# A change to a kernel

A Trainium2 kernel in Tile. Each change is traced through the code before it is run; then its result is given, and at the end why.

## The inputs

From the reference program:

~~~python
D_MODEL = 1024
BATCH = 1
SEQ = 256
DEPTH = 1
GDN_HEADS = 8
GDN_DK = 128
GDN_DV = 128
GDN_CONV = 4
GDN_CHUNK = 64
MLA_HEADS = 8
MLA_Q_RANK = 384
MLA_KV_RANK = 256
MLA_NOPE = 128
MLA_ROPE = 64
MLA_V = 128
ROPE_THETA = 10000.0
Q_BLOCK = 128
D_FF = 2816
FFN_CONV = 3
EPS = 1e-6
SPLIT_SIZES = (
    3 * GDN_HEADS * GDN_DK if GDN_DK == GDN_DV else 2 * GDN_HEADS * GDN_DK + GDN_HEADS * GDN_DV,
    GDN_HEADS * GDN_DV,
    GDN_HEADS,
    GDN_HEADS,
    MLA_Q_RANK,
    MLA_KV_RANK,
    MLA_ROPE,
    D_MODEL,
    D_MODEL,
)
D_IN = sum(SPLIT_SIZES)
SSD_EXPAND = 2
SSD_D_INNER = SSD_EXPAND * D_MODEL
SSD_HEAD_DIM = 64
SSD_N_HEADS = SSD_D_INNER // SSD_HEAD_DIM
SSD_N_GROUPS = 4
SSD_D_STATE = 128
SSD_CONV = 4
SSD_CHUNK = 128
SSD_CONV_DIM = SSD_D_INNER + 2 * SSD_N_GROUPS * SSD_D_STATE
ATT_HEAD_DIM = 64
ATT_N_HEADS = D_MODEL // ATT_HEAD_DIM
ATT_N_KV = 4
ATT_WINDOW = 128
ATT_BLOCK = 128
ATT_SCALE = ATT_HEAD_DIM ** -0.5
ROPE_THETA_2 = 500000.0
def setup_inputs(seed=0):
    out = dict(first_inputs(seed))
    for name, value in second_inputs(seed + 1).items():
        if name != "x":
            out[name + "_2"] = value
    return out
def setup_inputs(seed=0):
    import zlib
    import numpy as np
    out = dict(_drawn_inputs(seed))
    spreads = {}
    factors = {'mla_q_norm_g': 5.277,
     'mla_kv_norm_g': 2.962,
     'conv_b_2': 3.19,
     'ssd_norm_g_2': 3.843,
     'q_norm_g_2': 7.802,
     'k_norm_g_2': 8.0,
     'sinks_2': 52.976,
     'norm2_g_2': 2.867,
     'b_router_group_2': 7.979,
     'b_router_expert_2': 5.308}
    for name, (base, spread) in spreads.items():
        noise = np.random.default_rng([zlib.crc32(name.encode()), seed]).standard_normal(out[name].shape)
        drawn = base * np.exp(spread * noise) if base else spread * noise
        out[name] = __import__('jax').numpy.asarray(drawn.astype(out[name].dtype))
    for name, factor in factors.items():
        out[name] = (out[name] * factor).astype(out[name].dtype)
    return out
~~~

## The kernel

This version passes the check below. Parts that the changes do not touch are left out, as marked.

~~~python
import math
from contextlib import ExitStack, contextmanager
import numpy as np
import concourse.bass as bass
import concourse.tile as tile
from concourse import mybir
from concourse._compat import with_exitstack
F = mybir.dt.float32
R = mybir.dt.float32r
I32 = mybir.dt.int32
AF = mybir.ActivationFunctionType
OP = mybir.AluOpType
AX = mybir.AxisListType
PSUM = bass.MemoryType.PSUM
EPS = 1e-6
BIG = -float(2.0 ** 100)
MAGIC = float(0x5F3759DF)
def _consts():
    p = np.arange(128)
    f32 = np.float32
    parts = {}
    parts["ident"] = np.eye(128, dtype=f32)
# ... lines 23 to 30 left out
    for s in (1, 2, 4, 8, 16, 32, 64):
        j, i = p[:, None], p[None, :]
        lev.append(((i // (2 * s) == j // (2 * s)) & (i % (2 * s) >= s) & (j % (2 * s) < s)).astype(f32))
    parts["lev"] = np.concatenate(lev, axis=1)
    perm = np.zeros((128, 128), f32)
    perm[(p // 64) * 64 + (p % 64 + 32) % 64, p] = 1.0
# ... lines 37 to 42 left out
    parts["invf"] = np.tile(invf[None, :], (128, 1))
    parts["iota"] = np.tile(np.arange(32, dtype=f32)[None, :], (128, 1))
# ... lines 45 to 47 left out
    parts["iota64"] = np.tile(np.arange(64, dtype=f32)[None, :], (128, 1))
    parts["sel"] = ((p[:, None] % 32 == np.arange(32)[None, :]) & (p[:, None] < 64)).astype(f32)
    parts["desc"] = np.tile((8 - np.arange(8, dtype=f32))[None, :], (128, 1))
    return parts
_C = _consts()
_SETS = {
# ... lines 54 to 57 left out
_CARR = {s: np.ascontiguousarray(np.concatenate([_C[k] for k in ks], axis=1)) for s, ks in _SETS.items()}
PLAN1 = "G0 P1 L0 M0 A0 M1 A1 P2 ob0 G1 M2 A2 ob1 M3 A3 oa0 P3 G2 ob2 gb0 gb1 gb2 gb3 ob3 oa1 G3 cb0 ga0 ga1 ga2 ga3 oa2 oa3"
def pair(t, j):
    return t[:, 2 * j:2 * j + 2, :].rearrange("p a b -> p (a b)")
class Kern:
    def __init__(self, ctx, tc, aps, dbg=None):
        self.ctx, self.tc, self.nc, self.a = ctx, tc, tc.nc, aps
        self.dbg = dbg or {}
        self.flip = 0
    def pools(self):
        tc, e = self.tc, self.ctx.enter_context
        self.cst = e(tc.tile_pool(name="cst", bufs=1))
        self.tp = e(tc.tile_pool(name="tp", bufs=1))
        self.wp = e(tc.tile_pool(name="wp", bufs=1))
    def phase(self, es, name, n512, banks):
        e, tc = es.enter_context, self.tc
        self.ph = e(tc.tile_pool(name=name, bufs=1))
        self.ps = e(tc.tile_pool(name=name + "ps", bufs=1, space=PSUM))
        self.n512, self.banks = n512, banks
    def streams(self, *names):
        at = self.tc.cur_priority
        self.rank = {n: at + 20000 * i for i, n in enumerate(names)}
        self.tc.cur_priority = at + 20000 * len(names)
    @contextmanager
    def on(self, name):
        tc = self.tc
        keep, tc.cur_priority = tc.cur_priority, self.rank[name]
        yield
        self.rank[name], tc.cur_priority = tc.cur_priority, keep
    def T(self, w, name, dt=F):
        if w > 256:
            return self.ph.tile([128, 512], dt, name=name, tag="t512", bufs=self.n512)[:, :w]
        c, b = next((c, b) for c, b in ((32, 26), (128, 5), (256, 4)) if w <= c)
        return self.tp.tile([128, c], dt, name=name, tag=f"t{c}", bufs=b)[:, :w]
    def G(self, tag, bufs, name=None, dt=F):
        return self.ph.tile([128, 512], dt, name=name or tag, tag=tag, bufs=bufs)[:, :]
    def U8(self, name, dt=F):
        return self.tp.tile([128, 8, 256], dt, name=name, tag="u8", bufs=7)
    def bank(self, name="sm"):
        return self.ps.tile([128, 512], F, name=name, tag=name, bufs=self.banks[name])
    def consts(self, key, pool):
        n = _CARR[key].shape[1]
        t = pool.tile([128, n], F, name=key)
        self.nc.sync.dma_start(t, self.a[key])
        at = 0
        for k in _SETS[key]:
            w = _C[k].shape[1]
            self.c[k] = t[:, at:at + w]
            at += w
    def dump(self, key, ap, sl=None):
        if key in self.dbg:
            d = self.dbg[key]
            self.nc.sync.dma_start(d if sl is None else sl(d), ap)
    def rsqrt(self, v, n, name="rs"):
        nc = self.nc
        y, t = self.T(n, name), self.T(n, name + "t")
        nc.vector.tensor_scalar(y.bitcast(I32), v.bitcast(I32), -0.5, MAGIC, op0=OP.mult, op1=OP.add)
        for _ in range(3):
            nc.vector.scalar_tensor_tensor(t, y, -0.5, y, op0=OP.mult, op1=OP.mult)
            nc.vector.tensor_tensor(t, t, v, op=OP.mult)
            nc.vector.scalar_tensor_tensor(y, t, 1.5, y, op0=OP.add, op1=OP.mult)
        return y
    def rstd(self, ssq, n, scale, eps=EPS, name="rs"):
        v = self.T(n, name + "v")
        self.nc.vector.tensor_scalar(v, ssq, scale, eps, op0=OP.mult, op1=OP.add)
        return self.rsqrt(v, n, name)
    def softplus(self, x, n):
        nc = self.nc
        m, e, s, s2, p = (self.T(n, "sp" + c) for c in "mesqp")
        nc.vector.scalar_tensor_tensor(m, x, -1.0, x, op0=OP.mult, op1=OP.max)
        nc.scalar.activation(e, m, AF.Exp, scale=-1.0)
        nc.vector.tensor_scalar(s, e, 2.0, None, op0=OP.add)
        nc.vector.reciprocal(s, s)
# ... lines 131 to 139 left out
    NRAW, NHL = 4, 3
    def fetch(self, src, a, b):
        n = a * b
        raw = self.wp.tile([128, 2048], F, name="raw", tag="raw", bufs=self.NRAW)
        raw = raw[:, :n].rearrange("p (a b) -> p a b", a=a)
        self.nc.sync.dma_start(raw, src)
        return raw
    def parts(self, w):
        nc = self.nc
        _, a, b = w.shape
        out = []
        for nm in ("whi", "wlo"):
            t = self.wp.tile([128, 1024], R, name=nm, tag=nm, bufs=self.NHL)
            out.append(t[:, :a * b].rearrange("p (a b) -> p a b", a=a))
        nc.scalar.activation(out[0], w, AF.Copy)
        nc.vector.tensor_tensor(out[1], w, out[0].bitcast(F), op=OP.subtract)
        return out
    def parts4(self, w):
        nc = self.nc
        _, a, b, c = w.shape
        out = []
        for nm in ("whi", "wlo"):
            t = self.wp.tile([128, 1024], R, name=nm, tag=nm, bufs=self.NHL)
            out.append(t[:, :a * b * c].rearrange("p (a b c) -> p a b c", a=a, b=b))
        nc.scalar.activation(out[0], w, AF.Copy)
        nc.vector.tensor_tensor(out[1], w, out[0].bitcast(F), op=OP.subtract)
        return [t.rearrange("p a b c -> p a (b c)") for t in out]
    def split(self, src, hi, lo, scale=None):
        nc = self.nc
        if scale is None:
            nc.scalar.activation(hi, src, AF.Copy)
            nc.vector.tensor_tensor(lo, src, hi.bitcast(F), op=OP.subtract)
        else:
            nc.scalar.activation(hi, src, AF.Copy, scale=scale)
            nc.vector.scalar_tensor_tensor(lo, src, scale, hi.bitcast(F), op0=OP.mult, op1=OP.subtract)
    def mm3(self, out, a, b, first, last):
        mm = self.nc.tensor.matmul
        mm(out, a[0], b[0], start=first, stop=False)
        mm(out, a[0], b[1], start=False, stop=False)
        mm(out, a[1], b[0], start=False, stop=last)
    def feat(self, out, w, x, m=128):
        nk = w[0].shape[1]
        for k in range(nk):
            self.mm3(out, (w[0][:, k, :], w[1][:, k, :]), (x[0][:, k, :], x[1][:, k, :]), k == 0, k == nk - 1)
    def feat2(self, w, x, name="mm"):
        p = self.bank(name)
        for j in range(2):
            self.feat(p[:, j * 256:j * 256 + 256], self.parts(w[:, :, j * 128:j * 128 + 128]), x)
        return p
    def setup(self):
        nc, a = self.nc, self.a
        self.c = {}
        self.consts("consts", self.cst)
        with self.tc.tile_pool(name="c0", bufs=1) as c0:
            self.consts("consts0", c0)
            def rcopy(key):
                t = self.cst.tile([128, self.c[key].shape[1]], R, name=key + "r")
                nc.scalar.activation(t, self.c[key], AF.Copy)
                return t
            self.identr, self.negtr, self.negcr, self.negpr, self.selr = (
                rcopy(k) for k in ("ident", "negt", "negc", "negp", "sel"))
        def rows(name, items):
            t = self.T(128, name)
            at, off = 0, {}
            for key, ap, n in items:
                nc.sync.dma_start(t[at:at + n, :], ap)
                off[key] = at
                at += n
            pt = self.bank()
            nc.tensor.transpose(pt[:, :at], t[:at, :], self.c["ident"][:at, :at])
            o = self.cst.tile([128, 128], F, name=name + "T")
            nc.vector.tensor_copy(o[:, :at], pt[:, :at])
            return {k: o[:, off[k]:off[k] + n] for k, _, n in items}
        r = lambda ap: ap.rearrange("a (n p) -> (a n) p", p=128)
        self.v = {}
        self.v |= rows("va", [("qkvw", a["conv_qkv_w"][0].rearrange("k (n p) -> (k n) p", p=128), 96),
                              ("g1", r(a["norm_mix_g"]), 8), ("gq", r(a["mla_q_norm_g"]), 3),
                              ("gkv", r(a["mla_kv_norm_g"]), 2), ("gdn", r(a["gdn_norm_g"]), 1)])
        fw = a["conv_ffn_w"][0].rearrange("k (n p) -> k n p", p=128)
        self.v |= rows("vb", [("fw0", fw[0], 44), ("fw1", fw[1], 44), ("gf", r(a["norm_ffn_g"]), 8),
                              ("g3", r(a["norm1_g_2"]), 8), ("g4", r(a["norm2_g_2"]), 8)])
        self.v |= rows("vc", [("fw2", fw[2], 44), ("gs", r(a["ssd_norm_g_2"]), 16)])
        self.v |= rows("vd", [("xw", a["conv_w_2"][0].rearrange("k (n p) -> (k n) p", p=128), 96),
                              ("xb", r(a["conv_b_2"]), 24)])
        half = [self.v["qkvw"], self.v["fw0"][:, :22], self.v["fw1"][:, :22], self.v["fw2"][:, :22],
                self.v["xw"], self.v["xb"], self.v["gdn"]]
        for h in half:
            nc.vector.tensor_scalar(h, h, 0.5, None, op0=OP.mult)
        def brow(key, n):
            t = self.cst.tile([128, n], F, name="b_" + key)
            s = a[key]
            nc.sync.dma_start(t, bass.AP(tensor=s.tensor, offset=s.offset, ap=[[0, 128], [1, n]]))
            return t
        self.b = {k: brow(k, n) for k, n in (
            ("gdn_a_log", 8), ("gdn_dt_bias", 8), ("a_log_2", 32), ("dt_bias_2", 32), ("d_skip_2", 32),
            ("sinks_2", 16), ("b_router_group_2", 8), ("b_router_expert_2", 64), ("q_norm_g_2", 64),
            ("k_norm_g_2", 64))}
    def load_x(self):
        x = self.U8("x").rearrange("p (t a) b -> p t (a b)", t=2)
        self.nc.sync.dma_start(x, self.a["x"][0].rearrange("(t p) d -> p t d", p=128))
        return x
    def load_x4(self):
        out = []
        for i in range(4):
            t = self.T(512, "x4")
            self.nc.sync.dma_start(t, self.a["x"][0][(i // 2) * 128:(i // 2) * 128 + 128, (i % 2) * 512:(i % 2) * 512 + 512])
            out.append(t)
        return out
    def quarters(self, x):
        return x if isinstance(x, list) else [x[:, i // 2, (i % 2) * 512:(i % 2) * 512 + 512] for i in range(4)]
    def row_rstd(self, x, name):
        nc = self.nc
        q4, ssq = self.T(4, name + "q4"), self.T(2, name + "q")
        for i in range(4):
            junk = self.T(512, "junk")
            nc.scalar.activation(junk, self.quarters(x)[i], AF.Square, accum_out=q4[:, i:i + 1])
        nc.vector.tensor_tensor(ssq, q4[:, 0:4:2], q4[:, 1:4:2], op=OP.add)
        return self.rstd(ssq, 2, 1.0 / 1024, name=name)
    def norm_t(self, x, g, name):
        nc = self.nc
        rs = self.row_rstd(x, name)
        hi, lo = self.U8(name + "hi", R), self.U8(name + "lo", R)
        for half in range(2):
            xs = []
            for t in range(2):
                y = self.T(512, name + "x")
                nc.vector.tensor_scalar(y, self.quarters(x)[2 * t + half], rs[:, t:t + 1], None, op0=OP.mult)
                xs.append(y)
            for j in range(2):
                p = self.bank()
                for d in range(2):
                    for t in range(2):
                        nc.tensor.transpose(p[:, d * 256 + t * 128:d * 256 + t * 128 + 128],
                                            xs[t][:, (2 * j + d) * 128:(2 * j + d + 1) * 128], self.c["ident"])
                for d in range(2):
                    k = 4 * half + 2 * j + d
                    self.split(p[:, d * 256:d * 256 + 256], hi[:, k, :], lo[:, k, :], scale=g[:, k:k + 1])
        return hi, lo
    def conv2(self, p, out, taps, bias=None):
        nc = self.nc
        for i in range(2):
            o = slice(i * 256, i * 256 + 256)
            if bias is None:
                nc.scalar.activation(out[:, o], p[:, o], AF.Copy, scale=taps[i][0])
            else:
                nc.scalar.activation(out[:, o], p[:, o], AF.Identity, scale=taps[i][0], bias=bias[i])
        for i in range(2):
            for s, w in enumerate(taps[i][1:], 1):
                nc.vector.scalar_tensor_tensor(out[:, i * 256 + s:i * 256 + 256], p[:, i * 256:i * 256 + 256 - s], w,
                                               out[:, i * 256 + s:i * 256 + 256], op0=OP.mult, op1=OP.add)
    def silu_half(self, y, n, out=None):
        nc = self.nc
        t = self.T(n, "th")
        nc.scalar.activation(t, y, AF.Tanh)
        nc.vector.scalar_tensor_tensor(out if out is not None else y, t, 1.0, y, op0=OP.add, op1=OP.mult)
    def gdn_scalars(self, h):
# ... lines 296 to 308 left out
        bt = self.gs.tile([128, 2, 8], F, name="beta")
        nc.scalar.activation(bt, ptv[:, :, 8:16], AF.Tanh, scale=0.5)
        nc.vector.tensor_scalar(bt, bt, 0.5, 0.5, op0=OP.mult, op1=OP.add)
        sp = self.softplus(x.rearrange("p t h -> p (t h)"), 16)
        ea = self.T(8, "ea")
        nc.scalar.activation(ea, self.b["gdn_a_log"], AF.Exp)
        gl = self.gs.tile([128, 2, 8], F, name="glog")
# ... lines 316 to 321 left out
        gc = self.gs.tile([128, 2, 8], F, name="gcum")
        ng = self.gs.tile([128, 2, 8], F, name="ngcum")
        eg = self.gs.tile([128, 2, 8], F, name="eg")
        kd = self.gs.tile([128, 2, 8], F, name="kd")
# ... lines 326 to 330 left out
        nc.scalar.activation(kd, kd, AF.Exp)
        self.gd = dict(beta=bt, glog=gl, ng=ng, eg=eg, kd=kd)
        self.dump("glog", gl)
        self.dump("beta", bt)
    def gdn_proj(self, h, g):
# ... lines 336 to 338 left out
        for i in range(4):
            p = self.feat2(self.fetch(win[:, :, i * 1024 + g * 256:i * 1024 + g * 256 + 256], 8, 256), h)
            y = self.G("pr", 8)
            if i < 3:
                n0 = i * 8 + g * 2
                self.conv2(p, y, [[self.v["qkvw"][:, k * 24 + n:k * 24 + n + 1] for k in (3, 2, 1, 0)]
                                  for n in (n0, n0 + 1)])
                self.silu_half(y, 512)
            else:
                t = self.T(512, "th")
                nc.scalar.activation(t, p, AF.Tanh, scale=0.5)
                nc.vector.scalar_tensor_tensor(y, t, 1.0, p, op0=OP.add, op1=OP.mult)
            out.append(y)
        return out
    def gdn_group(self, g, proj):
        nc, c, mm = self.nc, self.c, self.nc.tensor.matmul
        qT, kT, vT, gate = proj
        U = range(4)
        sl = lambda u: slice(u * 128, u * 128 + 128)
        col = lambda t, u: t[:, u % 2, 2 * g + u // 2:2 * g + u // 2 + 1]
        gd = self.gd
        ident = c["ident"]
        def turned(src):
            p = self.bank()
            for u in U:
                nc.tensor.transpose(p[:, sl(u)], src[:, sl(u)], ident)
            return p
        pq = turned(qT)
        ssq = self.T(8, "ssq")
        junk = self.T(512, "gj")
        for u in U:
            nc.scalar.activation(junk[:, sl(u)], pq[:, sl(u)], AF.Square, accum_out=ssq[:, u:u + 1])
        pk = turned(kT)
        for u in U:
            nc.scalar.activation(junk[:, sl(u)], pk[:, sl(u)], AF.Square, accum_out=ssq[:, 4 + u:5 + u])
        rs = self.rstd(ssq, 8, 1.0, name="grs")
        bc = self.T(4, "bc")
        gview = lambda t: t[:, :, 2 * g:2 * g + 2].rearrange("p t h -> p h t")
        v4 = lambda t: t.rearrange("p (h t) -> p h t", h=2)
        nc.vector.tensor_tensor(v4(bc), v4(rs[:, 4:8]), gview(gd["beta"]), op=OP.mult)
        fk = self.T(4, "fk")
        nc.vector.tensor_tensor(v4(fk)[:, :, 0:1], v4(rs[:, 4:8])[:, :, 0:1], gview(gd["kd"])[:, :, 0:1], op=OP.mult)
        nc.vector.tensor_tensor(v4(fk)[:, :, 1:2], v4(bc)[:, :, 1:2], gview(gd["eg"])[:, :, 1:2], op=OP.mult)
        kb = self.G("gd", self.NGD, "kb")
        kx = self.G("gd", self.NGD, "kx")
        vb = self.G("gd", self.NGD, "vb")
        u3 = lambda t: t.rearrange("p (u d) -> p u d", u=4)
        bc4 = lambda t: t[:, :, None].to_broadcast([128, 4, 128])
        nc.vector.tensor_tensor(u3(kb), u3(pk), bc4(bc), op=OP.mult)
        nc.vector.tensor_tensor(u3(kx), u3(pk), bc4(fk), op=OP.mult)
        pv = turned(vT)
        for u in U:
            nc.scalar.activation(vb[:, sl(u)], pv[:, sl(u)], AF.Copy, scale=col(gd["beta"], u))
        pkb = turned(kb)
        kbT = self.G("gd", self.NGD, "kbT")
        nc.scalar.activation(kbT, pkb, AF.Copy)
        pd = self.bank()
        for u in U:
            mm(pd[:, sl(u)], col(gd["glog"], u).to_broadcast([128, 128]), c["tri"], start=u == 0, stop=False)
        mm(pd.rearrange("p (u d) -> p u d", u=4), self.identr, self.negtr[:, None, :].to_broadcast([128, 4, 128]),
           start=False, stop=True)
        dT = self.G("gd", self.NGD, "dT")
        for u in U:
            nc.scalar.activation(dT[:, sl(u)], pd[:, sl(u)], AF.Exp, bias=col(gd["ng"], u))
        nc.vector.tensor_tensor(u3(dT), u3(dT), bc4(rs[:, 4:8]), op=OP.mult)
        pkk = self.bank()
        for u in U:
            mm(pkk[:, sl(u)], kT[:, sl(u)], kbT[:, sl(u)], start=True, stop=True)
        lT = self.G("gd", self.NGD, "lT")
        nc.vector.tensor_tensor(lT, pkk, dT, op=OP.mult)
        pkq = self.bank()
        for u in U:
            mm(pkq[:, sl(u)], kT[:, sl(u)], qT[:, sl(u)], start=True, stop=True)
        aT = self.G("gd", self.NGD, "aT")
        nc.vector.tensor_tensor(aT, pkq, dT, op=OP.mult)
        m4 = lambda ap: ap[:, None, :].to_broadcast([128, 4, 128])
        lev = lambda i: m4(c["lev"][:, i * 128:i * 128 + 128])
        xT, x = self.G("gd", self.NGD, "xT"), self.G("gd", self.NGD, "xx")
        nc.vector.tensor_tensor(u3(xT), u3(lT), lev(0), op=OP.mult)
        nc.vector.tensor_tensor(u3(xT), m4(ident), u3(xT), op=OP.subtract)
        px = turned(xT)
        nc.scalar.activation(x, px, AF.Copy)
        for i in range(1, 7):
            mT = self.G("mT", 2)
            nc.gpsimd.tensor_tensor(u3(mT), u3(lT), lev(i), op=OP.mult)
            py = self.bank()
            for u in U:
                mm(py[:, sl(u)], mT[:, sl(u)], x[:, sl(u)], start=True, stop=True)
            y = self.G("gd", self.NGD, "yy")
            nc.scalar.activation(y, py, AF.Copy)
            p1 = self.bank()
            for u in U:
                mm(p1[:, sl(u)], y[:, sl(u)], xT[:, sl(u)], start=True, stop=True)
            if i < 6:
                p2 = self.bank()
                for u in U:
                    mm(p2[:, sl(u)], xT[:, sl(u)], y[:, sl(u)], start=True, stop=True)
                nc.vector.tensor_tensor(x, x, p2, op=OP.subtract)
            nc.vector.tensor_tensor(xT, xT, p1, op=OP.subtract)
        pu = self.bank()
        for u in U:
            mm(pu[:, sl(u)], xT[:, sl(u)], vb[:, sl(u)], start=True, stop=True)
        uu = self.G("gd", self.NGD, "uu")
        nc.scalar.activation(uu, pu, AF.Copy)
        pw = self.bank()
        for hh in range(2):
            u = 2 * hh + 1
            mm(pw[:, hh * 256:hh * 256 + 128], kx[:, sl(u)], xT[:, sl(u)], start=True, stop=True)
            mm(pw[:, hh * 256 + 128:hh * 256 + 256], kx[:, sl(u - 1)], uu[:, sl(u - 1)], start=True, stop=True)
        ws = self.G("gd", self.NGD, "ws")
        nc.scalar.activation(ws, pw, AF.Copy)
        wS = self.bank()
        for hh in range(2):
            w, s = ws[:, hh * 256:hh * 256 + 128], ws[:, hh * 256 + 128:hh * 256 + 256]
            u = 2 * hh + 1
            mm(wS[:, hh * 256:hh * 256 + 128], w, s, start=True, stop=True)
            mm(wS[:, hh * 256 + 128:hh * 256 + 256], qT[:, sl(u)], s, start=True, stop=True)
        wSv = wS.rearrange("p (h b d) -> p h b d", h=2, b=2)
        uv = uu.rearrange("p (h t d) -> p h t d", h=2, t=2)
        nc.vector.tensor_tensor(uv[:, :, 1, :], uv[:, :, 1, :], wSv[:, :, 0, :], op=OP.subtract)
        qs = self.G("gd", self.NGD, "qs")[:, :256]
        for hh in range(2):
            nc.scalar.activation(qs[:, hh * 128:hh * 128 + 128], wSv[:, hh, 1, :], AF.Copy,
                                 scale=col(gd["eg"], 2 * hh + 1))
        po = self.bank()
        for u in U:
            mm(po[:, sl(u)], aT[:, sl(u)], uu[:, sl(u)], start=True, stop=True)
        o = self.G("gd", self.NGD, "oo")
        ov = o.rearrange("p (h t d) -> p h t d", h=2, t=2)
        pov = po.rearrange("p (h t d) -> p h t d", h=2, t=2)
        nc.scalar.activation(ov[:, :, 0, :], pov[:, :, 0, :], AF.Copy)
        nc.vector.tensor_tensor(ov[:, :, 1, :], pov[:, :, 1, :], qs.rearrange("p (h d) -> p h d", h=2), op=OP.add)
        sq = self.T(4, "sq")
        nc.vector.tensor_scalar(sq, rs[:, 0:4], 128.0 ** -0.5, None, op0=OP.mult)
        oq = self.T(4, "oq")
        for u in U:
            nc.scalar.activation(junk[:, sl(u)], o[:, sl(u)], AF.Square, scale=sq[:, u:u + 1],
                                 accum_out=oq[:, u:u + 1])
        ro = self.rstd(oq, 4, 1.0 / 128, name="ors")
        nc.vector.tensor_tensor(ro, ro, sq, op=OP.mult)
        on = self.G("gd", self.NGD, "on")
        nc.vector.tensor_tensor(u3(on), u3(o), bc4(ro), op=OP.mult)
        pt = turned(on)
        of = self.G("gd", self.NGD, "of")
        nc.vector.scalar_tensor_tensor(of, pt, self.v["gdn"], gate, op0=OP.mult, op1=OP.mult)
        out = self.T(512, "ofhi", R), self.T(512, "oflo", R)
        self.split(of, *out)
        self.dump("o_a", of, lambda d: d[:, g * 512:g * 512 + 512])
        return out
    def attend(self, p, scale, sink=None, bank="sm"):
        nc = self.nc
        nm = self.T(2, "nm")
        nc.vector.tensor_reduce(nm[:, 0:1], p[:, 0:128], axis=AX.X, op=OP.max)
        nc.vector.tensor_reduce(nm[:, 1:2], p[:, 128:384], axis=AX.X, op=OP.max)
        if sink is not None:
            nc.vector.tensor_scalar(nm, nm, scale, sink, op0=OP.mult, op1=OP.max)
            nc.vector.tensor_scalar(nm, nm, -1.0, None, op0=OP.mult)
        else:
            nc.vector.tensor_scalar(nm, nm, -scale, None, op0=OP.mult)
        e = self.ph.tile([128, 384], F, name="pe", tag="pe", bufs=3)
        sm = self.T(2, "sm")
        nc.scalar.activation(e[:, 0:128], p[:, 0:128], AF.Exp, scale=scale, bias=nm[:, 0:1], accum_out=sm[:, 0:1])
        nc.scalar.activation(e[:, 128:384], p[:, 128:384], AF.Exp, scale=scale, bias=nm[:, 1:2],
                             accum_out=sm[:, 1:2])
        if sink is not None:
            es = self.T(2, "es")
            nc.scalar.activation(es, nm, AF.Exp, bias=sink)
            nc.vector.tensor_tensor(sm, sm, es, op=OP.add)
        nc.vector.reciprocal(sm, sm)
        nc.vector.tensor_scalar(e[:, 0:128], e[:, 0:128], sm[:, 0:1], None, op0=OP.mult)
        nc.vector.tensor_scalar(e[:, 128:384], e[:, 128:384], sm[:, 1:2], None, op0=OP.mult)
        pt = self.bank(bank)
        for i in range(3):
            nc.tensor.transpose(pt[:, i * 128:i * 128 + 128], e[:, i * 128:i * 128 + 128], self.c["ident"])
        eT = self.ph.tile([128, 384], F, name="pT", tag="pe", bufs=3)
        nc.scalar.activation(eT, pt[:, :384], AF.Copy)
        return eT
    def mla_latent(self, h):
        nc, c = self.nc, self.c
        win = self.a["w_in"][0].rearrange("(k p) n -> p k n", p=128)
        raw = []
        for i in range(3):
# ... lines 521 to 525 left out
            else:
# ... lines 527 to 533 left out
                self.kpe = self.ml.tile([128, 256], F, name="kpe")
                self.rope1(kp, self.kpe)
            raw.append(y)
        at = lambda i: raw[i // 2][:, (i % 2) * 256:(i % 2) * 256 + 256]
        pn = self.bank()
        for i in range(5):
            sq = self.T(256, "lsq")
            nc.scalar.activation(sq, at(i), AF.Square)
            o = pn[:, 0:256] if i < 3 else pn[:, 256:512]
            nc.tensor.matmul(o, c["ones"], sq, start=i in (0, 3), stop=i in (2, 4))
        rs = []
        for i, n in enumerate((384, 256)):
# ... lines 546 to 549 left out
        b2 = self.ml.tile([128, 2, 256], R, name="latb")
        hi = [a8[:, i, :] for i in range(5)]
        lo = [a8[:, 5 + i, :] for i in range(3)] + [b2[:, i, :] for i in range(2)]
        for i in range(5):
            g = self.v["gq"][:, i:i + 1] if i < 3 else self.v["gkv"][:, i - 3:i - 2]
            r = rs[0 if i < 3 else 1]
            nc.vector.scalar_tensor_tensor(at(i), at(i), g, r, op0=OP.mult, op1=OP.mult)
            self.split(at(i), hi[i], lo[i])
        self.latq = a8[:, 0:3, :], a8[:, 5:8, :]
        self.latkv = a8[:, 3:5, :], b2
    def rope1(self, x, out, bank="sm"):
        nc = self.nc
        p = self.bank(bank)
        nc.tensor.matmul(p[:, :256], self.c["perm"], x, start=True, stop=True)
        t = self.T(256, "rp")
        nc.vector.tensor_tensor(t, p[:, :256], self.c["sin"], op=OP.mult)
        nc.vector.tensor_tensor(out, x, self.c["cos"], op=OP.mult)
        nc.vector.tensor_tensor(out, out, t, op=OP.add)
    def mla_proj(self, g):
        nc = self.nc
        xq, xkv = self.latq, self.latkv
        tile = lambda n, w: self.ph.tile([128, 512], F, name=n, tag="aq", bufs=self.NAQ)[:, :w]
# ... lines 572 to 600 left out
    def mla_attn(self, g, qn, qpe, kn, vv):
        nc, mm = self.nc, self.nc.tensor.matmul
        out = [self.ph.tile([128, 512], R, name=n, tag="ob", bufs=2) for n in ("obhi", "oblo")]
        for hh in range(2):
            ps = self.bank("at")
            q0, q1 = slice(hh * 256, hh * 256 + 128), slice(hh * 256 + 128, hh * 256 + 256)
            ka = slice(hh * 256, hh * 256 + 256)
# ... lines 608 to 613 left out
            mm(ps[:, 256:384], self.identr, self.negcr, start=False, stop=True)
            eT = self.attend(ps, 192.0 ** -0.5, bank="at")
            po = self.bank("at")
            mm(po[:, 0:256], vv[:, hh * 128:hh * 128 + 128], eT[:, 0:256], start=True, stop=False)
            mm(po[:, 128:256], vv[:, 256 + hh * 128:256 + hh * 128 + 128], eT[:, 256:384], start=False, stop=True)
# ... lines 619 to 624 left out
    def gate(self, h, wbr, c0, dst, js=range(4)):
        for j in js:
            p = self.feat2(self.fetch(wbr[:, :, c0 + j * 256:c0 + j * 256 + 256], 8, 256), h)
            self.nc.scalar.activation(pair(dst, j), p, AF.Tanh, scale=0.5)
    def out_part(self, w, g, o, acc):
        raw = self.fetch(w[:, 2 * g:2 * g + 2, :], 2, 1024)
# ... lines 631 to 644 left out
    def gated(self, t, y, j, add=None):
        nc = self.nc
        nc.vector.scalar_tensor_tensor(pair(y, j), pair(t, j), 1.0, pair(y, j), op0=OP.add, op1=OP.mult)
        if add is not None:
            nc.vector.tensor_tensor(pair(y, j), pair(y, j), pair(add, j), op=OP.add)
    def mix_out(self, x, y, w):
        out = self.accum()
        late = None
        for j in range(4):
            m = self.T(512, "mhi", R), self.T(512, "mlo", R)
            self.split(y(j), *m)
            if late:
                late()
            late = (lambda j, m: lambda: self.accum_mm(out, m, self.fetch(w[:, 2 * j:2 * j + 2, :], 2, 1024),
                                                       j == 0, j == 3))(j, m)
        late()
        self.accum_add(x, out, 0.5)
    def branch(self, h, wbr, c0, w, x, nk, j):
        nc = self.nc
        t = self.T(512, "mt")
        nc.scalar.activation(t, self.feat2(self.fetch(wbr[:, :, c0 + j * 256:c0 + j * 256 + 256], 8, 256), h),
                             AF.Tanh, scale=0.5)
        py = self.bank("mm")
        ws = [self.fetch(w[:, k0:k0 + 8, j * 256:j * 256 + 256], 8, 256) for k0 in range(0, nk, 8)]
        for i in range(2):
            for k0 in range(0, nk, 8):
                wt = self.parts(ws[k0 // 8][:, :, i * 128:i * 128 + 128])
                for k in range(8):
                    K = k0 + k
# ... lines 674 to 676 left out
    def merge_first(self, h, wbr, first):
        acc = self.U8("acc")
        for j in range(4):
            t, py = self.branch(h, wbr, *first, j)
            self.nc.vector.scalar_tensor_tensor(acc[:, 2 * j:2 * j + 2, :].rearrange("p a b -> p (a b)"), t, 1.0, py,
                                                op0=OP.add, op1=OP.mult)
        return acc
# ... lines 684 to 693 left out
            nc.vector.tensor_tensor(t, t, acc[:, 2 * j:2 * j + 2, :].rearrange("p a b -> p (a b)"), op=OP.add)
            m = self.T(512, "mhi", R), self.T(512, "mlo", R)
            self.split(t, *m)
            if late:
                late()
            late = (lambda j, m: lambda: self.accum_mm(out, m, self.fetch(wout[:, 2 * j:2 * j + 2, :], 2, 1024),
                                                       j == 0, j == 3))(j, m)
        late()
        self.accum_add(x, out, 0.5)
    def accum(self):
        return [self.bank(n) for n in (("at", "at", "sm", "sm") if "at" in self.banks else ("sm",) * 4)]
    def accum_mm(self, out, m, w, first, last):
        for k in range(2):
            wt = self.parts(w[:, k:k + 1, :])
            for t in range(2):
                s = slice(k * 256 + t * 128, k * 256 + t * 128 + 128)
                for n in range(2):
                    c = slice(n * 512, n * 512 + 512)
                    self.mm3(out[2 * t + n], (m[0][:, s], m[1][:, s]), (wt[0][:, 0, c], wt[1][:, 0, c]),
                             first and k == 0, last and k == 1)
    def accum_add(self, x, out, scale):
        for i in range(4):
            xv = x[:, i // 2, (i % 2) * 512:(i % 2) * 512 + 512]
            self.nc.vector.scalar_tensor_tensor(xv, out[i], scale, xv, op0=OP.mult, op1=OP.add)
    def block1(self):
        tc, a = self.tc, self.a
        wt = lambda n: a[n][0].rearrange("(k p) n -> p k n", p=128)
        with ExitStack() as es:
            e = es.enter_context
            self.phase(es, "ph1", 5, {"mm": 3, "sm": 3, "at": 2})
            self.NGD, self.NAQ = 9, 5
            x = self.load_x4()
            self.setup()
            self.gs = e(tc.tile_pool(name="gs", bufs=1))
            self.ml = e(tc.tile_pool(name="ml", bufs=1))
            self.consts("consts1", self.ml)
            h = self.norm_t(x, self.v["g1"], "n1")
            self.streams("chain", "attn", "fill")
            ya, yb, ta, tb = None, None, None, None
            proj, mla, oa, ob = {}, {}, {}, {}
            win, woa, wob = wt("w_in"), wt("w_o_gdn"), wt("w_o_mla")
            with self.on("chain"):
                self.gdn_scalars(h)
                proj[0] = self.gdn_proj(h, 0)
            for step in PLAN1.split():
                op, g = step[:-1], int(step[-1])
                if op == "G":
                    with self.on("chain"):
                        oa[g] = self.gdn_group(g, proj.pop(g))
                elif op == "A":
                    with self.on("attn"):
                        ob[g] = self.mla_attn(g, *mla.pop(g))
                else:
                    with self.on("fill"):
                        if op == "P":
                            proj[g] = self.gdn_proj(h, g)
                        elif op == "L":
                            self.mla_latent(h)
                        elif op == "M":
                            mla[g] = self.mla_proj(g)
                        elif op == "oa":
                            ya = ya or self.U8("ya")
                            self.out_part(woa, g, oa.pop(g), ya)
                        elif op == "ob":
                            yb = yb or self.U8("yb")
                            self.out_part(wob, g, ob.pop(g), yb)
                        elif op == "ga":
                            ta = ta or self.U8("ta")
# ... lines 762 to 769 left out
            def y(j):
                self.gated(ta, ya, j, yb)
                return pair(ya, j)
# ... lines 773 to 775 left out
    def block1b(self, x):
        with ExitStack() as es:
            self.phase(es, "ph2", 14, {"mm": 3, "sm": 5})
            h = self.norm_t(x, self.v["gf"], "n2")
            self.ffn(x, h)
            self.dump("x2", x)
# ... lines 782 to 806 left out
    def brow2(self, key):
        s = self.a[key]
        out = []
        for i in range(2):
            g = self.T(512, "gfin")
            self.nc.sync.dma_start(g, bass.AP(tensor=s.tensor, offset=s.offset + i * 512, ap=[[0, 128], [1, 512]]))
            out.append(g)
        return out
    def final_norm(self, x):
        g = self.brow2("norm_final_g")
        rs = self.row_rstd(x, "nf")
        for t in range(2):
            for i in range(2):
                xv = x[:, t, i * 512:i * 512 + 512]
                self.nc.vector.scalar_tensor_tensor(xv, xv, rs[:, t:t + 1], g[i], op0=OP.mult, op1=OP.mult)
    def win2(self):
        return self.a["w_in_2"][0].rearrange("(k p) n -> p k n", p=128)
    def ssd_scalars(self, h):
# ... lines 825 to 838 left out
        dt = self.gs.tile([128, 64], F, name="dt")
# ... lines 840 to 848 left out
        ac = self.gs.tile([128, 64], F, name="ac")
        na = self.gs.tile([128, 64], F, name="na")
        eac = self.gs.tile([128, 32], F, name="eac")
        dte = self.gs.tile([128, 32], F, name="dte")
# ... lines 853 to 860 left out
        acT = self.gs.tile([64, 256], R, name="acT")
# ... lines 862 to 864 left out
    def ssd_group(self, h, g):
        nc, c, mm, sd = self.nc, self.c, self.nc.tensor.matmul, self.sd
# ... lines 867 to 869 left out
        for i in range(3):
# ... lines 871 to 873 left out
            else:
                wt = self.wp.tile([128, 2048], F, name="raw", tag="raw", bufs=self.NRAW)
# ... lines 876 to 888 left out
        def evac(t, p):
            z = self.T(512, "zs")
            nc.scalar.activation(z, p, AF.Tanh, scale=0.5)
            nc.vector.scalar_tensor_tensor(z, z, 1.0, p, op0=OP.add, op1=OP.mult)
            zs.append(z)
# ... lines 894 to 928 left out
        for hp in range(4):
# ... lines 930 to 944 left out
            for i in range(2):
                j = 2 * hp + i
                for t in range(2):
                    o = slice(i * 256 + t * 128, i * 256 + t * 128 + 128)
                    mm(yb[t][:, j * 64:j * 64 + 64], e[:, o], xdt[t][:, j * 64:j * 64 + 64], start=True, stop=True)
        ssq = self.T(2, "zq")
        for t in range(2):
            nc.vector.tensor_tensor(xd[t], yb[t], xd[t], op=OP.add)
            nc.vector.tensor_tensor(xd[t], xd[t], zs[t], op=OP.mult)
            junk = self.T(512, "junk")
            nc.scalar.activation(junk, xd[t], AF.Square, accum_out=ssq[:, t:t + 1])
        rs = self.rstd(ssq, 2, 1.0 / 2048, name="zrs")
        nc.vector.tensor_scalar(rs, rs, 0.5, None, op0=OP.mult)
        for t in range(2):
            nc.vector.tensor_scalar(xd[t], xd[t], rs[:, t:t + 1], None, op0=OP.mult)
        so = [(self.T(512, "sohi", R), self.T(512, "solo", R)) for _ in range(2)]
        for j in range(2):
# ... lines 962 to 966 left out
            for d in range(2):
                k = 4 * g + 2 * j + d
                o = slice(d * 256, d * 256 + 256)
                self.split(p[:, o], so[j][0][:, o], so[j][1][:, o], scale=self.v["gs"][:, k:k + 1])
            if "ssd" in self.dbg:
                for d in range(2):
# ... lines 973 to 996 left out
    def tokmm(self, x, w, nk, n0, n, kstep, evac):
        banks = [self.bank("mm") for _ in range(2)]
        for k0 in range(0, nk, kstep):
            kk = min(kstep, nk - k0)
            raw = self.fetch(w[:, k0:k0 + kk, n0:n0 + n], kk, n)
            for k1 in range(0, kk, 2):
                wt = self.parts(raw[:, k1:k1 + 2, :])
                for t in range(2):
                    for k in range(2):
                        K = k0 + k1 + k
# ... lines 1007 to 1011 left out
    def rope2(self):
# ... lines 1013 to 1033 left out
        self.sn = self.gs.tile([128, 2, 8], F, name="sn")
        self.cs = self.gs.tile([128, 2, 8], F, name="cs")
# ... lines 1036 to 1040 left out
    def head_norm(self, p, nh, g, out, t):
        nc = self.nc
        n = nh * 64
        v = lambda x: x.rearrange("p (h d) -> p h d", h=nh)
        sq = self.T(n, "hsq")
        nc.scalar.activation(sq, p, AF.Square)
        ssq = self.T(nh, "hs")
        nc.vector.tensor_reduce(ssq, v(sq), axis=AX.X, op=OP.add)
        rs = self.rstd(ssq, nh, 1.0 / 64, name="hrs")
        nc.vector.tensor_tensor(v(out), v(p), rs[:, :, None].to_broadcast([128, nh, 64]), op=OP.mult)
        nc.vector.tensor_tensor(v(out), v(out), g[:, None, :].to_broadcast([128, nh, 64]), op=OP.mult)
# ... lines 1052 to 1061 left out
    def swa_kv(self, h):
        nc = self.nc
        self.vv = self.gs.tile([128, 2, 256], F, name="vv2")
        self.kT = self.gs.tile([128, 4, 256], F, name="kT2")
        kd = []
        def evac(t, p):
            nc.scalar.activation(self.vv[:, t, :], p[:, 256:512], AF.Copy)
            k = self.T(256, "kk")
            self.head_norm(p[:, 0:256], 4, self.b["k_norm_g_2"], k, t)
            d = self.T(512, "kd")
            nc.vector.tensor_copy(d.rearrange("p (h r d) -> p h r d", h=4, r=2),
                                  k.rearrange("p (h d) -> p h d", h=4)[:, :, None, :].to_broadcast([128, 4, 2, 64]))
            kd.append(d)
# ... lines 1075 to 1085 left out
        def evac(t, p):
            q = self.T(512, "qq")
            self.head_norm(p, 8, self.b["q_norm_g_2"], q, t)
            qs.append(q)
# ... lines 1090 to 1102 left out
        nc, mm = self.nc, self.nc.tensor.matmul
# ... lines 1104 to 1126 left out
    def block2(self, x):
        tc, a, nc = self.tc, self.a, self.nc
        wt = lambda n: a[n][0].rearrange("(k p) n -> p k n", p=128)
        with ExitStack() as es:
            self.phase(es, "ph3", 24, {"mm": 3, "sm": 5})
            self.final_norm(x)
            self.dump("x3", x)
            h = self.norm_t(x, self.v["g3"], "n3")
            self.gs = es.enter_context(tc.tile_pool(name="gs2", bufs=1))
# ... lines 1136 to 1153 left out
            def second(j):
                c0 = 6688 + j * 256
                t = self.T(512, "mt")
                nc.scalar.activation(t, self.feat2(self.fetch(self.win2()[:, :, c0:c0 + 256], 8, 256), h),
                                     AF.Tanh, scale=0.5)
                nc.vector.scalar_tensor_tensor(t, t, 1.0, ys[:, 2 * j:2 * j + 2, :].rearrange("p a b -> p (a b)"),
                                               op0=OP.add, op1=OP.mult)
                return t
            self.merge(x, h, None, acc, second, wt("w_out_2"))
            self.dump("x4", x)
    def h2_parts(self, x):
        nc = self.nc
# ... lines 1166 to 1182 left out
    def router_weights(self):
        nc, a = self.nc, self.a
        w = self.gs.tile([128, 8, 72], F, name="wr")
        nc.sync.dma_start(w[:, :, 0:8], a["w_router_group_2"][0].rearrange("(k p) g -> p k g", p=128))
        we = a["w_router_expert_2"][0].rearrange("g (k p) e -> p k g e", p=128)
        for k in range(8):
            nc.sync.dma_start(w[:, k, 8:72].rearrange("p (g e) -> p g e", g=8), we[:, k])
        self.wr = w
    def first_max(self, v, name):
        nc = self.nc
        mx, m2 = self.T(2, name + "m"), self.T(2, name + "n")
        e = self.T(16, name + "e").rearrange("p (t g) -> p t g", t=2)
        oh = self.T(16, name + "o").rearrange("p (t g) -> p t g", t=2)
        b = lambda t: t[:, :, None].to_broadcast([128, 2, 8])
        nc.vector.tensor_reduce(mx, v, axis=AX.X, op=OP.max)
        nc.vector.tensor_tensor(e, v, b(mx), op=OP.is_equal)
        nc.vector.tensor_tensor(e, e, self.c["desc"][:, None, :].to_broadcast([128, 2, 8]), op=OP.mult)
        nc.vector.tensor_reduce(m2, e, axis=AX.X, op=OP.max)
        nc.vector.tensor_tensor(oh, e, b(m2), op=OP.is_equal)
        return oh, mx
    def route(self, hT):
        nc, c, mm = self.nc, self.c, self.nc.tensor.matmul
# ... lines 1205 to 1221 left out
        pg = self.T(2, "pg")
        nc.vector.tensor_reduce(pg, d, axis=AX.X, op=OP.add)
        nc.vector.reciprocal(pg, pg)
        tmp = self.T(128, "rt")
# ... lines 1226 to 1228 left out
        el = self.T(16, "el").rearrange("p (t e) -> p t e", t=2)
        nc.vector.tensor_reduce(el, t4.rearrange("p t g e -> p t e g"), axis=AX.X, op=OP.add)
        o1, v1 = self.first_max(el, "f1")
        nc.vector.scalar_tensor_tensor(el, o1, BIG, el, op0=OP.mult, op1=OP.add)
# ... lines 1233 to 1248 left out
        A = self.T(128, "rA")
        self.W = self.gs.tile([128, 2, 64], F, name="rW")
        self.rk = self.gs.tile([128, 2, 64], F, name="rk")
# ... lines 1252 to 1260 left out
        mx = self.T(1, "ov")
        nc.vector.tensor_reduce(mx, rk, axis=AX.X, op=OP.max)
        p = self.bank()
        nc.tensor.transpose(p[:1, :128], mx, c["ident"])
        m1 = self.T(1, "ov1")
        nc.vector.tensor_reduce(m1[:1, :], p[:1, :128], axis=AX.X, op=OP.max)
        ge = self.T(8, "ov8")
        nc.vector.tensor_scalar(ge[:1, 0:7], self.c["iota"][:1, 1:8], 32.0, None, op0=OP.mult)
        nc.vector.tensor_scalar(ge[:1, 0:7], ge[:1, 0:7], m1[:1, :], None, op0=OP.is_le)
        nc.vector.tensor_reduce(m1[:1, :], ge[:1, 0:7], axis=AX.X, op=OP.add)
        self.rounds = self.gs.tile([1, 1], I32, name="rounds")
        nc.vector.tensor_copy(self.rounds, m1[:1, :])
    def expert_gather(self, h2, b):
        nc, mm = self.nc, self.nc.tensor.matmul
        S = self.T(512, "S", R)
        SW = self.T(512, "SW")
# ... lines 1277 to 1298 left out
        SWT = self.T(512, "SWT")
        nc.vector.tensor_copy(SWT, p)
        return xT, SWT
    def fetch2(self, src, a, b):
        raw = self.ph.tile([128, 2048], F, name="raw2", tag="raw2", bufs=self.NRAW2)
        raw = raw.rearrange("p (a b) -> p a b", a=a)
        self.nc.sync.dma_start(raw, src)
        return raw
    def moe(self, x, h2):
        nc, a, c, mm = self.nc, self.a, self.c, self.nc.tensor.matmul
        r = lambda n: a[n][0].rearrange("e (k p) n -> e p k n", p=128)
        wg, wu, wd = r("w_gate_e_2"), r("w_up_e_2"), r("w_down_e_2")
        pads = self.ph.tile([128, 2048], R, name="pads")
        nc.gpsimd.memset(pads.bitcast(F), 0.0)
        pads = pads.rearrange("p (j i k s) -> p j i k s", j=4, i=2, k=2)
        gathered, zs, py = {}, {}, {}
        ring = [0]
        def up(n):
            zz = self.T(512, "zz")
            for i in range(2):
                e = 2 * n + i
                pz = self.bank("mm")
                for k0 in range(0, 8, 4):
                    if k0 == 0:
                        raw = self.wp.tile([128, 2048], F, name="raw", tag="raw", bufs=self.NRAW)
                    else:
                        raw = self.ph.tile([128, 2048], F, name="raw2", tag="raw2", bufs=self.NRAW2)
# ... lines 1326 to 1329 left out
                    for k1 in range(0, 4, 2):
                        wt = self.parts(rv[:, k1:k1 + 2, :])
                        for k in range(2):
                            K = k0 + k1 + k
# ... lines 1334 to 1338 left out
        def down(n):
# ... lines 1340 to 1344 left out
            th = self.T(128, "mth")
            nc.scalar.activation(th, pf[:, 0:128], AF.Tanh, scale=0.5)
            nc.vector.scalar_tensor_tensor(th, th, 1.0, pf[:, 0:128], op0=OP.add, op1=OP.mult)
            nc.vector.tensor_tensor(th, th, pf[:, 128:256], op=OP.mult)
# ... lines 1349 to 1370 left out
        def scatter(b):
            SWT = gathered.pop(b)[1]
            for t in range(2):
                for m in range(2):
                    p = self.bank()
                    for q in range(2):
                        mm(p, SWT[:, q * 256 + t * 128:q * 256 + t * 128 + 128], py[2 * b + q][m],
                           start=q == 0, stop=q == 1)
                    xv = x[:, t, m * 512:m * 512 + 512]
                    nc.vector.tensor_tensor(xv, xv, p, op=OP.add)
# ... lines 1381 to 1390 left out
    def overflow(self, x, h2):
        nc, a, c, mm = self.nc, self.a, self.c, self.nc.tensor.matmul
# ... lines 1393 to 1397 left out
        base = self.gs.tile([128, 1], F, name="base")
        ecnt = self.gs.tile([128, 1], F, name="ecnt")
        nc.vector.memset(base, 0.0)
        with tc.For_i(0, n) as _:
            nc.vector.tensor_scalar(base, base, 32.0, None, op0=OP.add)
            nc.vector.memset(ecnt, 0.0)
            with tc.For_i(0, 64) as e:
                raw = [self.wp.tile([128, 2048], F, name="raw", tag="raw", bufs=self.NRAW) for _ in range(3)]
# ... lines 1406 to 1416 left out
                nc.vector.tensor_tensor(tmp, tmp, o2, op=OP.mult)
                nc.vector.tensor_reduce(re, tmp, axis=AX.X, op=OP.add)
                nc.vector.tensor_scalar(re, re, -1.0, base, op0=OP.add, op1=OP.subtract)
                nc.vector.tensor_tensor(tmp, self.W, o2, op=OP.mult)
                nc.vector.tensor_reduce(we, tmp, axis=AX.X, op=OP.add)
                S, SW = self.T(64, "xS"), self.T(64, "xSW")
                for t in range(2):
# ... lines 1424 to 1439 left out
                th = self.T(256, "xth")
                nc.scalar.activation(th[:32, :], pz[:32, 0:256], AF.Tanh, scale=0.5)
                nc.vector.scalar_tensor_tensor(th[:32, :], th[:32, :], 1.0, pz[:32, 0:256], op0=OP.add, op1=OP.mult)
                nc.vector.tensor_tensor(th[:32, :], th[:32, :], pz[:32, 256:512], op=OP.mult)
# ... lines 1444 to 1451 left out
                SWT = self.T(256, "xST")
# ... lines 1453 to 1465 left out
    def block3(self, x):
        tc = self.tc
        with ExitStack() as es:
            self.gs = es.enter_context(tc.tile_pool(name="gs3", bufs=1))
            self.phase(es, "ph4", 13, {"mm": 3, "sm": 5})
            self.NRAW2 = 4
            self.router_weights()
            h2, hT = self.h2_parts(x)
            self.route(hT)
            self.moe(x, h2)
            self.overflow(x, h2)
            self.nc.sync.dma_start(self.a["out"][0].rearrange("(t p) d -> p t d", p=128), x)
_NAMES = (
# ... lines 1479 to 1486 left out
def tile_two_blocks(ctx: ExitStack, tc: tile.TileContext, aps):
    k = Kern(ctx, tc, aps)
    k.pools()
    x = k.block1()
    k.block1b(x)
    k.block2(x)
    k.block3(x)
def kernel(**inputs):
# ... lines 1495 to 1498 left out
    for name in _NAMES + tuple(_SETS):
        a = _CARR[name] if name in _SETS else np.ascontiguousarray(inputs[name])
        arrays[f"in_{name}"] = a
        aps[name] = nc.dram_tensor(f"in_{name}", a.shape, mybir.dt.from_np(a.dtype), kind="ExternalInput").ap()
    aps["out"] = nc.dram_tensor("out_0", (1, 256, 1024), F, kind="ExternalOutput").ap()
# ... lines 1504 to 1507 left out
~~~

## The check

Each version is built for the chip and then run in the instruction-level simulator with its race detector on. The run must end, and the outputs must be finite and agree with the reference within bounds. A version can fail by a data race, a semaphore race, a deadlock, NaN or inf, wrong values, a read of memory that it has not written, or a refusal by the build. The simulator fills memory that was never written with NaN and refuses most reads of bytes that still belong to an earlier tile. Tile gives a tile its slot at its first write; tiles of one tag take their slots in the order in which the code first writes them, while other ready work may be reordered; a deadlock over slots is found when the kernel is built. The race detector takes semaphore waits and drains, with what follows from them, as order. Queue order serves between TensorE's matmuls and transposes, except in the row-tile case below; on another engine it does not order a compute instruction's write after an earlier compute instruction's read, whatever the distance. It also counts as data races, when nothing orders them, two engines on one PSUM bank and 32-partition quadrant, reads included; two matmuls from different row tiles of one tiling mode into one bank and quadrant; and two Pool instructions in which different Q7 cores both read or both write the same 16 partitions, the cores being counted from each operand's start partition. A wait on an engine's compute instruction covers its earlier compute instructions. Most reads of SBUF or PSUM bytes last written under another tensor's name are refused, padding included.

## Change 1, to the kernel above

~~~diff
--- before.py
+++ after.py
@@ -365,7 +365,7 @@
             return p
         pq = turned(qT)
         ssq = self.T(8, "ssq")
-        junk = self.T(512, "gj")
+        junk = self.G("gd", self.NGD, "gj")
         for u in U:
             nc.scalar.activation(junk[:, sl(u)], pq[:, sl(u)], AF.Square, accum_out=ssq[:, u:u + 1])
         pk = turned(kT)
@@ -471,6 +471,7 @@
         sq = self.T(4, "sq")
         nc.vector.tensor_scalar(sq, rs[:, 0:4], 128.0 ** -0.5, None, op0=OP.mult)
         oq = self.T(4, "oq")
+        junk = self.G("gd", self.NGD, "gj")
         for u in U:
             nc.scalar.activation(junk[:, sl(u)], o[:, sl(u)], AF.Square, scale=sq[:, u:u + 1],
                                  accum_out=oq[:, u:u + 1])
@@ -481,7 +482,7 @@
         pt = turned(on)
         of = self.G("gd", self.NGD, "of")
         nc.vector.scalar_tensor_tensor(of, pt, self.v["gdn"], gate, op0=OP.mult, op1=OP.mult)
-        out = self.T(512, "ofhi", R), self.T(512, "oflo", R)
+        out = [self.ph.tile([128, 512], R, name=n, tag="ob", bufs=2) for n in ("ofhi", "oflo")]
         self.split(of, *out)
         self.dump("o_a", of, lambda d: d[:, g * 512:g * 512 + 512])
         return out
~~~

### Trace

1. The diff, hunk by hunk.
 - Hunk 1: the first `junk` in `gdn_group` moves from tag `t512` (5 slots in ph1) to tag `gd` (`self.NGD` = 9).
 - Hunk 2: a second `junk` of tag `gd` is made before the `o` squares.
 - Hunk 3: `ofhi`/`oflo` leave `t512` for tag `ob`, `bufs=2`, dtype R, [128, 512]. The return value becomes a list.

2. Does the first `junk` overfill `gd`? It is written by the q and k squares and last touched there, since hunk 2 rebinds the name. The next `gd` tiles are kb, kx, vb, kbT, dT, lT, aT, xT, xx. kb is done after `turned(kb)`, kbT after `pkk`, and dT after aT. In trips i = 1 and 3 the live set is kx, vb, lT, aT, xT, xx, yy: seven of nine. No live set exceeds nine.

3. Second `junk`: live near it are oo, qs, and perhaps uu or ws finishing; then come on and of. Each of its 128-column slices is written by ScalarE and never read. Operands are fp32 SBUF [128, 512], legal for ScalarE, and no byte is read before a write. Nothing fails here.

4. Types and space. `ob` tiles were already [128, 512] R with `bufs=2` in `mla_attn`, so the tag keeps its size, and `t512` and `gd` keep theirs. `self.split(of, *out)` unpacks a list as well as a tuple. `self.ph` is the same pool as in `mla_attn`. The build has no size objection.

5. Who shares tag `ob`? `mla_attn` has `out = [self.ph.tile([128, 512], R, name=n, tag="ob", bufs=2) for n in ("obhi", "oblo")]`. Each call takes both slots, and now each `gdn_group` call takes both as well. In PLAN1 order, with both streams issuing: G0, A0, A1, G1, A2, A3, G2, G3. First writes within the tag follow that code order, so the G0 pair comes first, then the A0 pair.

6. When is the G0 pair released? `oa[g] = self.gdn_group(...)` keeps it, and the reader is `self.out_part(woa, g, oa.pop(g), ya)` at step `oa0`. The plan runs "G0 P1 L0 M0 A0 M1 A1 P2 ob0 G1 M2 A2 ob1 M3 A3 oa0". So A0's pair cannot be first written until oa0's matmuls have read G0's pair.

7. Question: can the scheduler pull oa0 ahead of all that? Priorities allow reordering, but slots of each tag are still given in code order. The body of `out_part` is partly left out; its printed line is `raw = self.fetch(w[:, 2 * g:2 * g + 2, :], 2, 1024)`, so 2 × 1024 columns of weights. The `whi`/`wlo` tiles hold 1024 columns each with `NHL` = 3, so splitting such a fetch takes two of each, as `accum_mm` does.

8. By hand: ob0 takes two `whi` slots, and its matmuls against A0's output cannot run, so neither slot returns. One slot remains for G1/M2-side work; M2's parts can rotate through it. ob1 needs two more and also waits on attention output, A1, which queues behind A0. That is four held against three. oa0's `whi` follows ob1's in the tag, so oa0 cannot get its weights. The cycle is: A0 pair waits for oa0's reads; oa0's parts wait for ob0 and ob1 parts to be freed; those wait for the A0 pair.

9. Does this rest wholly on the unseen lines of `out_part`? A second route uses attention's banks. `at` has 2 banks, and `po` is one of them for each hh. With the A0 pair unwritable, A0's two results stay there if they are evacuated directly into the pair (those lines are left out). A1 then gets no score bank, and M1's tiles in `aq` (5 slots) stay held, so M2 and M3 starve before oa0. Both routes point the same way.

10. Was the earlier version free of this? There A0 found `ob` empty, and A1's pair waited only for ob0, which depends on A0 and weights placed before it. G0's pair sat in `t512`, two of five slots, leaving three turning over until oa0. The move to `ob` is what closes the loop.

11. Later steps repeat it: the G1 pair lies between A1 and A2 and is held until oa1, long after ob2 and ob3. Renaming or priorities cannot separate them with two slots.

12. Weighing: the two `junk` moves are harmless. The `ob` sharing forms a slot cycle on every schedule that keeps tag order, and it is found when the kernel is built, before any value or race matters. Forecast: deadlock.

Verdict before the run: it deadlocks (chance of passing: 3 in 100).

### Result

The version deadlocked.

~~~text
DeadlockException: Deadlock detected!
Tile obhi_1498 (needed by I-1527, InstActivation from kernel.py::170) is waiting for a slot of tag 'ob' of pool 'ph1' (bufs=2); all of that tag's slots are held by ofhi_874, oflo_875.
Tile at_1650 (needed by I-1651, InstMatmult from kernel.py::610) is waiting for a slot of tag 'at' (without tag= or offset=, a tile's tag is its name) of pool 'ph1ps' (bufs=2); all of that tag's slots are held by at_1524, at_1553.
Tile whi_2350 (needed by I-2352, InstActivation from kernel.py::154) is waiting for a slot of tag 'whi' (without tag= or offset=, a tile's tag is its name) of pool 'wp' (bufs=3); all of that tag's slots are held by whi_1987, whi_2019, whi_2337.
Tile raw_2604 (needed by I-2605, InstDMACopy from kernel.py::145) is waiting for a slot of tag 'raw' (without tag= or offset=, a tile's tag is its name) of pool 'wp' (bufs=4); all of that tag's slots are held by raw_2334, raw_2388, raw_2484, raw_2550.
If the tiles on a line above must be live at the same time, raise bufs= for their tag or give some of them another tag.
  line 1505, in kernel: with tile.TileContext(nc) as tc:
~~~

## Trying a fix

Steps 5, 6 and 8 found it: ofhi_874 and oflo_875 hold both `ob` slots, obhi_1498 waits, and `at`, `whi` (3) and `raw` (4) fill behind it. The pair needs slots outside attention's ring; tag `gd` supplies them without added bytes.

~~~diff
--- before.py
+++ after.py
@@ -483,5 +483,5 @@
         of = self.G("gd", self.NGD, "of")
         nc.vector.scalar_tensor_tensor(of, pt, self.v["gdn"], gate, op0=OP.mult, op1=OP.mult)
-        out = [self.ph.tile([128, 512], R, name=n, tag="ob", bufs=2) for n in ("ofhi", "oflo")]
+        out = self.G("gd", self.NGD, "ofhi", R), self.G("gd", self.NGD, "oflo", R)
         self.split(of, *out)
         self.dump("o_a", of, lambda d: d[:, g * 512:g * 512 + 512])
~~~

Attention regains both `ob` slots, and no space is added. Each later group starts with the previous pair held, so seven of nine `gd` slots remain, exactly the peak of kx, vb, lT, aT, xT, xx, yy. G2 may wait for oa0 and G3 for oa1, but both outputs come earlier in code and need nothing of those groups. The risk is the missing margin, or a `gd` user in left-out lines; a pass is likely. Chance of passing: 86 in 100.

The patched version passed the check.

The run confirms that the loop is gone and that `gd` can carry the pairs; the patched version was not run on a chip. The patch cures the fault and keeps all three moves out of `t512`. It gives up slack: G2 finds only five `gd` slots until `oa0` has read G0's pair, and G3 likewise until `oa1`. So the try's seven free slots hold for G1 at once, but for G2 and G3 only after those reads. That `oa0` and `oa1` need nothing of those groups rests partly on left-out lines of `out_part`; the pass supports it. The pass does not measure the peak of seven, and whether left-out lines use `gd` stayed open.

## Why change 1 failed

The rule comes from the check's text and the message: tiles of one tag get their slots in code order, and a slot returns only after its last use. In the first passing kernel G0's pair used two of the five `t512` slots, so `ob` served attention alone and A0's pair did not depend on `oa0`. The patched version separates the two users again.

On a chip. The build stops while the instructions are being ordered, so no program exists and nothing reaches a chip.

The trace in hindsight. The first forecast, deadlock, was right. Steps 5, 6 and 8 decided it. Step 8 was likely wrong in one part: it let M2's weights rotate through the third `whi` slot and put the block at ob1, with "four held against three". The ids suggest that M2's own `whi_2337` holds that slot while M2's next tile, `whi_2350`, waits, before ob1's are reached; the message does not say what keeps `whi_2337` held. Step 9 assumed a direct evacuation of `po` from unprinted lines; the two held `at` banks and the waiting copy at line 170, in `split`, support it. No line of the message names tag `aq`, the last link of the route that step 9 gave. Step 10 was wrong that three `t512` slots turn over until `oa0`: G1's pair, made before `oa0` in code, can take two more and leave one. Step 11's repetition at later groups was not run, and its "long after ob2 and ob3" is wrong for ob3, which `oa1` follows directly in the plan. Step 2's count, that no live set exceeds nine, was of one group without its result pair; in the patched version the held pairs use the same nine slots.

To carry over. When a result tile moves to a tag that another stage already uses, set out the first writes and last reads of both users in plan order, and, where the slots are too few for both, check that no later holder must finish before the earlier one's reader can run. Include the weight slots which that reader itself needs.
